# Two-layer network with delta-rule, attention, recurrent mixers, feed-forward and routed experts

A Trainium2 kernel in Tile, and a series of changes to it. Each change is traced through the code, then its result is given.

The kernel carries 256 tokens of width 1024 in `self.x` through `mixer_ab`, a dense feed-forward, `mixer_cd` and a top-2 mixture of eight experts, and `final` writes the normed result. Weights stream by DMA into rotating `raw` slots, and `split` turns them into F32R `hi` and `lo` tiles for the products of `mm3` in PSUM. In `mixer_ab` a chain of Python generators, `filler`, is advanced by `pump` so that projections and attention fill the gaps of the triangular solve. The scalar and vector engines evacuate PSUM, and the framework derives all semaphores from tile accesses. Pools on the left and right side of SBUF are opened and closed by phase, and a tile waits until its slot and its bytes are released.

## The inputs

The reference program's inputs, by name, type and shape:

~~~text
x: float32 [1, 256, 1024]
c: float32 [1, 1024]
rel_bias: float32 [32, 8]
ada_w: float32 [2, 1024, 6144]
ada_b: float32 [2, 6144]
norm_mix_w: float32 [2, 1024]
norm_ffn_w: float32 [2, 1024]
final_norm_w: float32 [1024]
ab_w_in: float32 [1, 1024, 2832]
attn_sinks: float32 [1, 8]
dn_conv_w: float32 [1, 4, 1536]
dn_a_log: float32 [1, 8]
dn_dt_bias: float32 [1, 8]
dn_norm_w: float32 [1, 64]
ab_w_out: float32 [1, 1024, 1024]
ffn_w_gate: float32 [1, 1024, 2816]
ffn_w_up: float32 [1, 1024, 2816]
ffn_w_down: float32 [1, 2816, 1024]
cd_w_in: float32 [1, 1024, 3584]
lru_conv_w: float32 [1, 4, 1024]
lru_conv_b: float32 [1, 1024]
lru_gate_a_w: float32 [1, 8, 128, 128]
lru_gate_a_b: float32 [1, 1024]
lru_gate_x_w: float32 [1, 8, 128, 128]
lru_gate_x_b: float32 [1, 1024]
lru_lambda: float32 [1, 1024]
sconv_w: float32 [1, 3, 512]
cd_w_out: float32 [1, 1536, 1024]
moe_router_w: float32 [1, 1024, 8]
moe_router_b: float32 [1, 8]
moe_w_gate: float32 [1, 8, 1024, 3584]
moe_w_up: float32 [1, 8, 1024, 3584]
moe_w_down: float32 [1, 8, 3584, 1024]
~~~

## The kernel

This version passes the check below. Parts that the changes do not touch are left out, as marked.

~~~python
import itertools
from contextlib import ExitStack
import numpy as np
import concourse.bass as bass
import concourse.tile as tile
from concourse import mybir
F32 = mybir.dt.float32
F32R = mybir.dt.float32r
BF16 = mybir.dt.bfloat16
I32 = mybir.dt.int32
AF = mybir.ActivationFunctionType
ALU = mybir.AluOpType
AX = mybir.AxisListType
PSUM = bass.MemoryType.PSUM
P = 128
T = 256
D = 1024
EPS = 1e-6
FF = 2816
FFE = 3584
NE = 8
NCH = FFE // 512
COLS = dict(c=8, ada=96, nm=16, nf=16, dnc=48, lcw=32, lcb=8, gab=8, gxb=8, lam=8, scw=12)
# ... lines 24 to 27 left out
NCOL = _o
CONSTS = dict(ident=128, bones=128, tri64=128, stri=128, id64=64, mneg=64, m8d=64, mb8=64, mb16=64,
# ... lines 30 to 34 left out
NCONST = _o
# ... lines 36 to 41 left out
    def put(name, a):
        out[:, KOFF[name][0]:KOFF[name][1]] = a
# ... lines 44 to 64 left out
def layout(i):
    f = {k: np.asarray(v) for k, v in i.items()}
    A = {}
# ... lines 68 to 116 left out
class K:
    def __init__(self, tc, A, out, dbg=None):
        self.tc, self.nc, self.A, self.out, self.dbg = tc, tc.nc, A, out, dbg or {}
    def dump(self, name, ap):
        if name in self.dbg:
            self.nc.gpsimd.dma_start(self.dbg[name], ap)
    def col(self, name, i, n=1):
        o = COFF[name][0] + i
        return self.colp[:, o:o + n]
    def kc(self, name):
        return self.konst[:, KOFF[name][0]:KOFF[name][1]]
    def raw(self, src):
        self.nraw = (self.nraw + 1) % (self.n1 + self.n2)
        t = (self.rawp if self.nraw < self.n1 else self.rawp2).tile([P, 2048], F32, name="raw")
        a, b = src.shape[1:]
        self.nc.sync.dma_start(t[:, :a * b], src.rearrange("p a b -> p (a b)"))
        return t[:, :a * b].rearrange("p (a b) -> p a b", a=a)
    def split(self, src):
        a, b = src.shape[1:]
        self.nhl = (self.nhl + 1) % (self.m1 + self.m2)
        pool = self.hlp if self.nhl < self.m1 else self.hlp2
        hi = pool.tile([P, 1024], F32R, name="hi")
        lo = pool.tile([P, 1024], F32R, name="lo")
        hv = hi[:, :a * b].rearrange("p (a b) -> p a b", a=a)
        lv = lo[:, :a * b].rearrange("p (a b) -> p a b", a=a)
        self.nc.scalar.copy(hv, src)
        self.nc.vector.tensor_tensor(lv, src, hv.bitcast(F32), op=ALU.subtract)
        return hv, lv
    def halves(self, src, by):
        r = self.raw(src)
        n = src.shape[1 if by == 'k' else 2] // 2
        for s in range(2):
            hs = slice(s * n, s * n + n)
            yield s, self.split(r[:, hs] if by == 'k' else r[:, :, hs])
# ... lines 151 to 156 left out
    def ada_col(self, l, j, dst, plus1):
        nc = self.nc
        for u in range(4):
            raw = self.raw(self.A['adaw'][l * 24 + j * 4 + u])
            for h in range(2):
                q = 2 * u + h
                junk = self.ap.tile([P, D], BF16, name="ajunk", bufs=1)
                nc.vector.scalar_tensor_tensor(junk, raw[:, h], 1.0, self.crow, op0=ALU.mult, op1=ALU.mult,
                                               accum_out=dst[:, q:q + 1])
        nc.vector.tensor_tensor(dst, dst, self.col('ada', l * 48 + j * 8, 8), op=ALU.add)
        if plus1 is not None:
            nc.vector.scalar_tensor_tensor(dst, dst, 1.0, plus1, op0=ALU.add, op1=ALU.mult)
    def ada_row(self, l, j, dst, plus1=None, v=None):
        nc = self.nc
        if v is None:
            v = self.ap.tile([P, 8], F32, name="vcol", bufs=2)
        self.ada_col(l, j, v, plus1)
        for h in range(2):
            ps = self.psm.tile([P, 4, P], F32, name="ms")
# ... lines 176 to 180 left out
    def rstd(self, pool, junk_tag="cv"):
        nc = self.nc
        ss = pool.tile([P, 4], F32, name="ss")
        for t in range(2):
            for h in range(2):
                hs = slice(h * 512, h * 512 + 512)
                junk = pool.tile([P, 512], F32, name="junk", tag=junk_tag, bufs=2)
                nc.scalar.activation(junk, self.x[:, t, hs], AF.Square, accum_out=ss[:, 2 * t + h:2 * t + h + 1])
        r = pool.tile([P, 2], F32, name="rstd")
        nc.vector.tensor_tensor(r, ss[:, 0:4:2], ss[:, 1:4:2], op=ALU.add)
        nc.scalar.activation(r, r, AF.Sqrt, bias=self.eps, scale=1.0 / D)
        nc.vector.reciprocal(r, r)
        return r
    def norm_T(self, pool, Acol, shcol, tags=("kbe", "kdec"), busy=False):
        nc = self.nc
        r = self.rstd(pool)
        xs = [pool.tile([P, D], F32, name=f"xs{t}", tag=tg) for t, tg in enumerate(tags)]
# ... lines 198 to 204 left out
        hi = self.xtp.tile([P, 8, T], F32R, name="xhi", tag="xhi")
        lo = self.xtp.tile([P, 8, T], F32R, name="xlo", tag="xlo")
        for k in range(8):
            ps = self.psp.tile([P, T], F32, name="cb", bufs=4)
            for t in range(2):
                nc.tensor.transpose(ps[:, t * P:(t + 1) * P], xs[t][:, k * P:(k + 1) * P], self.kc('ident'))
            fk = pool.tile([P, T], F32, name="fk", tag="Ub", bufs=2)
# ... lines 212 to 215 left out
    def proj_chan(self, units, xT, sink):
        for u, src in enumerate(units):
            ps = self.psp.tile([P, 2, T], F32, name="pj", bufs=3)
            for s, (hv, lv) in self.halves(src, 'c'):
                for k in range(8):
                    self.mm3(ps[:, s], (hv[:, k], lv[:, k]), (xT[0][:, k], xT[1][:, k]), k == 0, k == 7)
                if s == 1:
                    sink(u, ps)
                yield
    def residual(self, ps, t, h, grow, pool):
        nc = self.nc
        hs = slice(h * 512, h * 512 + 512)
        tmp = pool.tile([P, 512], F32, name="rtmp", tag="Ub", bufs=2)
        nc.vector.tensor_tensor(tmp, ps, grow[:, hs], op=ALU.mult)
        nc.vector.tensor_tensor(self.x[:, t, hs], self.x[:, t, hs], tmp, op=ALU.add)
    def softplus_small(self, pool, y, shape, tag):
        nc = self.nc
        a, e, z, q = (pool.tile(shape, F32, name=tag + n) for n in 'aezq')
# ... lines 234 to 246 left out
    def mixer_ab(self, xT, wk, fill):
# ... lines 248 to 252 left out
        def cb():
            return self.psp.tile([P, 8, 64], F32, name="cb", bufs=4)
        def flat(ap):
            return ap.rearrange("p g c -> p (g c)")
        def conv_in(b, w0, tag, nrm):
            cv = wk.tile([P, 4, T], F32, name="cv", tag=tag, bufs=2 if tag == "cv" else 1)
            ss = []
            def sink(u, ps):
                pad = wk.tile([P, 2, 259], F32, name="cpad", bufs=2)
                nc.gpsimd.memset(pad[:, :, 0:3], 0.0)
                nc.scalar.copy(pad[:, :, 3:], ps)
                us = slice(2 * u, 2 * u + 2)
                for s in range(2):
                    q = 2 * u + s
                    def w(tap):
                        return self.col('dnc', tap * 12 + w0 * 4 + q)
                    nc.scalar.activation(cv[:, q], ps[:, s], AF.Copy, scale=w(3))
                    for tap in range(3):
                        nc.vector.scalar_tensor_tensor(cv[:, q], pad[:, s, tap:tap + T], w(tap), cv[:, q],
                                                       op0=ALU.mult, op1=ALU.add)
                nc.scalar.activation(cv[:, us], cv[:, us], AF.Silu)
                if nrm is not None:
                    sq = wk.tile([P, 2, T], F32, name="sq", tag="sq", bufs=2)
                    nc.scalar.activation(sq, cv[:, us], AF.Square)
                    if u == 0:
                        ss.append(cb())
                    sf = flat(ss[0])
                    for t in range(2):
                        for s in range(2):
                            o = t * 8 + (2 * u + s) * 2
                            nc.tensor.matmul(sf[:, o:o + 2], sq[:, s, t * P:(t + 1) * P], bones[:, 0:P:64],
                                             start=True, stop=True)
                    if u == 1:
                        nc.scalar.activation(nrm, sf[:, 0:16], AF.Sqrt, bias=self.eps)
                        nc.vector.reciprocal(nrm, nrm)
            return cv, self.proj_chan([A['abw'][1 + 2 * b + v] for v in range(2)], xT, sink)
        va = wk.tile([P, 2, P], F32, name="va")
        ab = wk.tile([P, 2, 16], F32, name="ab")
        kaT = wk.tile([P, T], F32, name="kaT")
        def small():
            hv, lv = self.split(self.raw(A['abs']))
            ps = self.psp.tile([P, 512], F32, name="pj", bufs=3)
            for k in range(8):
                self.mm3(ps[:, 0:T], (hv[:, k], lv[:, k]), (xT[0][:, k], xT[1][:, k]), k == 0, k == 7)
            abT = wk.tile([16, T], F32, name="abT", tag="Y", bufs=2)
            nc.scalar.copy(abT, ps[0:16, 0:T])
            pt = cb()
            for t in range(2):
                nc.tensor.transpose(flat(pt)[:, t * 16:t * 16 + 16], abT[:, t * P:(t + 1) * P], ident[0:16, 0:16])
            nc.vector.tensor_copy(ab.rearrange("p t h -> p (t h)"), flat(pt)[:, 0:32])
        def kv_sink(u, ps):
            nc.scalar.copy(kaT, ps[:, 0])
            vT = wk.tile([P, T], F32, name="vT", tag="Y", bufs=2)
            nc.scalar.copy(vT, ps[:, 1])
            pt = cb()
            for t in range(2):
                nc.tensor.transpose(flat(pt)[:, t * P:(t + 1) * P], vT[:, t * P:(t + 1) * P], ident)
            nc.scalar.copy(va.rearrange("p t c -> p (t c)"), flat(pt)[:, 0:T])
        rk = wk.tile([P, 16], F32, name="rk")
        rq = wk.tile([P, 16], F32, name="rq")
        kn, gk = conv_in(0, 1, "kn", rk)
        small()
        for _ in gk:
            pass
        for _ in self.proj_chan([A['abw'][0]], xT, kv_sink):
            pass
        qn, gq = conv_in(1, 0, "qn", rq)
        vc, gv = conv_in(2, 2, "cv", None)
        qaT = wk.tile([P, 4, T], F32, name="qaT", tag="DB")
        def qa_sink(u, ps):
            nc.scalar.copy(qaT[:, 2 * u:2 * u + 2], ps)
        gw = wk.tile([P, 2, 8, 64], F32, name="gw")
        def gate_proj():
            pgt = [self.psp.tile([P, 512], F32, name="pj", bufs=3) for t in range(2)]
            for u in range(2):
                for s, (hv, lv) in self.halves(A['abg'][u], 'k'):
                    for kk in range(2):
                        k = u * 4 + s * 2 + kk
                        for t in range(2):
                            ts_ = slice(t * P, (t + 1) * P)
                            self.mm3(pgt[t], (xT[0][:, k, ts_], xT[1][:, k, ts_]), (hv[:, kk], lv[:, kk]), k == 0, k == 7)
                    if k == 7:
                        for t in range(2):
                            nc.scalar.activation(gw[:, t].rearrange("p h d -> p (h d)"), pgt[t], AF.Silu)
                        nc.vector.tensor_tensor(gw, gw, self.rowp[:, None, None, 32:96].to_broadcast([P, 2, 8, 64]),
                                                op=ALU.mult)
                    yield
        oT = []
        def attention():
            rsum, mx8, neg, es = (wk.tile([P, 2, 8], F32, name=n) for n in ("rsum", "mx8", "neg", "es"))
            sinks = self.rowp[:, 0:8]
            bias = []
            for kv in range(2):
                for i2 in range(2):
                    bias.append(wk.tile([P, 2, T], F32, name=f"bias{kv}", tag=("sq", "cpad")[kv], bufs=2))
                    nc.scalar.dma_start(bias[-1], A['bias'][:, kv * 4 + i2 * 2:kv * 4 + i2 * 2 + 2])
            oT.append(self.xtp.tile([P, 8, T], F32R, name="ohi", tag="xhi"))
            oT.append(self.xtp.tile([P, 8, T], F32R, name="olo", tag="xlo"))
            rounds = [(kv, t) for kv in range(2) for t in range(2)]
            pms = {}
            def scores(kv, t):
# ... lines 354 to 357 left out
                pm = pms[kv, t] = wk.tile([P, 4, nk], F32, name="pm", tag=f"pm{t}")
                for i2 in range(0, 4, 2):
                    lg = self.psp.tile([P, 2, nk], F32, name="pj", bufs=3)
# ... lines 361 to 378 left out
            def values(kv, t):
                e = slice(kv * 64, kv * 64 + 64)
                pm = pms.pop((kv, t))
                pT = wk.tile([P, 2, 4, P], F32, name="pT", bufs=1)
                for s in range(t + 1):
                    pp = self.psp.tile([P, 4, P], F32, name="pj", bufs=3)
                    for i in range(4):
                        nc.tensor.transpose(pp[:, i], pm[:, i, s * P:(s + 1) * P], ident)
                    nc.scalar.copy(pT[:, s], pp)
                po = self.psp.tile([P, 4, P], F32, name="pj", bufs=3)
                for i in range(4):
                    for s in range(t + 1):
                        nc.tensor.matmul(po[e, i], va[:, s, e], pT[:, s, i], start=s == 0, stop=s == t)
                ts_ = slice(t * P, (t + 1) * P)
                nc.scalar.copy(oT[0][e, 0:4, ts_], po[e])
                nc.vector.tensor_tensor(oT[1][e, 0:4, ts_], po[e], oT[0][e, 0:4, ts_].bitcast(F32), op=ALU.subtract)
# ... lines 395 to 401 left out
        filler = itertools.chain(gq, gv, self.proj_chan([A['abw'][7 + v] for v in range(2)], xT, qa_sink), gate_proj(), attention())
        def pump(n):
            for _ in range(n):
                next(filler, None)
        beta = wk.tile([P, 2, 8], F32, name="beta")
        nc.scalar.activation(beta, ab[:, :, 0:8], AF.Sigmoid)
        y = wk.tile([P, 2, 8], F32, name="ydt")
        nc.vector.tensor_tensor(y, ab[:, :, 8:16], self.rowp[:, None, 16:24].to_broadcast([P, 2, 8]), op=ALU.add)
        sp = self.softplus_small(wk, y, [P, 2, 8], "sg")
        ea = wk.tile([P, 8], F32, name="ea")
        nc.scalar.activation(ea, self.rowp[:, 8:16], AF.Exp)
        g = wk.tile([P, 2, 8], F32, name="g")
        nc.vector.scalar_tensor_tensor(g, sp, -1.0, ea[:, None, :].to_broadcast([P, 2, 8]),
                                       op0=ALU.mult, op1=ALU.mult)
        pg = self.psp.tile([P, 512], F32, name="cb", bufs=4)
# ... lines 417 to 423 left out
        gc = wk.tile([P, 16], F32, name="gc")
        gl = wk.tile([P, 48], F32, name="gl")
# ... lines 426 to 428 left out
        egl = wk.tile([P, 48], F32, name="egl")
        nc.scalar.activation(egl, gl, AF.Exp)
        eg = wk.tile([P, 16], F32, name="eg")
        nc.scalar.activation(eg, gc, AF.Exp)
        bf = beta.rearrange("p t h -> p (t h)")
        beg = wk.tile([P, 16], F32, name="beg")
# ... lines 435 to 438 left out
        DT = wk.tile(M4, F32, name="DT")
        DB = wk.tile(M4, F32, name="DB", tag="DB")
        for hh in range(2):
            E = wk.tile(H3, F32, name="E", tag="E", bufs=2)
# ... lines 443 to 448 left out
        def row(v, hh):
            E = wk.tile(H3, F32, name="E", tag="E", bufs=2)
# ... lines 451 to 454 left out
        brk = wk.tile([P, 16], F32, name="brk")
# ... lines 456 to 472 left out
        U = wk.tile(M4, F32, name="U", tag="U")
# ... lines 474 to 476 left out
        UD = wk.tile(W8, F32, name="UD", tag="S", bufs=4)
        LB = wk.tile([P, 16, 8, 8], F32, name="LB", tag="DB")
        for hh in range(2):
            tm = wk.tile(H3, F32, name="tmpm", tag="E", bufs=2)
# ... lines 481 to 483 left out
            E8 = wk.tile([P, 8, 8, 8], F32, name="E8", tag="E", bufs=2)
            nc.vector.tensor_tensor(E8, UD[:, gs, None, :].to_broadcast([P, 8, 8, 8]),
                                    kc('id8')[:, None, :, None].to_broadcast([P, 8, 8, 8]), op=ALU.mult)
            pl = cb()
            nc.tensor.matmul(flat(pl), self.b8, E8.rearrange("p g c j -> p (g c j)"), start=True, stop=True)
            nc.scalar.copy(LB[:, gs].rearrange("p g c j -> p (g c j)"), flat(pl))
        TT8 = wk.tile(W8, F32, name="TT8", tag="S", bufs=4)
        nc.gpsimd.tensor_copy(TT8, kc('id8')[:, None, :].to_broadcast(W8))
        pr = wk.tile([P, 16, 8], F32, name="pr8")
        rd = wk.tile([P, 16], F32, name="rd8")
        pump(4)
        for st in range(1, 8):
            nc.vector.tensor_tensor(pr[:, :, :st], TT8[:, :, 0:st], LB[:, :, 0:st, st], op=ALU.mult)
            nc.vector.tensor_reduce(rd, pr[:, :, :st], axis=AX.X, op=ALU.add)
            nc.vector.tensor_tensor(TT8[:, :, st], TT8[:, :, st], rd, op=ALU.subtract)
        Tm = wk.tile(M4, F32, name="Tm", tag="Tm")
        TT = wk.tile(M4, F32, name="TT")
        Tm, TT = [Tm[:, h] for h in range(2)], [TT[:, h] for h in range(2)]
        G4 = [P, 8, 8, 8]
        mx = kc('mexp').rearrange("p (b c) -> p b c", c=8)[:, None].to_broadcast(G4)
        for h in range(2):
            nc.vector.tensor_tensor(TT[h].rearrange("p g (b c) -> p g b c", c=8),
                                    TT8[:, h * 8:h * 8 + 8, None, :].to_broadcast(G4), mx, op=ALU.mult)
            pt = cb()
            for gi in range(8):
                for j in range(2):
                    r = slice(j * 64, j * 64 + 64)
                    nc.tensor.matmul(pt[r, gi], TT[h][r, gi], kc('id64')[r], start=True, stop=True)
            nc.scalar.copy(Tm[h], pt)
            pump(1)
        def blockmm(dst, a, b):
            for gi in range(8):
                for j in range(2):
                    r = slice(j * 64, j * 64 + 64)
                    nc.tensor.matmul(dst[r, gi], a[r, gi], b[r, gi], start=True, stop=True)
        for b, mname in ((8, 'mb8'), (16, 'mb16')):
            Ys = []
            for h in range(2):
                Ub = wk.tile(H3, F32, name="Ub", tag="Ub", bufs=2)
                nc.gpsimd.tensor_tensor(Ub, U[:, h], kc(mname)[:, None, :].to_broadcast(H3), op=ALU.mult)
                Y = wk.tile(H3, F32, name="Y", tag="Y", bufs=2)
                py = cb()
                blockmm(py, Ub, Tm[h])
                nc.scalar.copy(Y, py)
                pump(1)
                Ys.append(Y)
            for h in range(2):
                Y = Ys[h]
                p1 = cb()
                blockmm(p1, TT[h], Y)
                pump(1)
                p2 = cb()
                blockmm(p2, Y, TT[h])
                nc.vector.tensor_tensor(Tm[h], Tm[h], p1, op=ALU.subtract)
                nc.vector.tensor_tensor(TT[h], TT[h], p2, op=ALU.subtract)
        Ys = []
        for h in range(2):
            py = cb()
            Y = wk.tile([P, 8, 32], F32, name="Y", tag="Y", bufs=2)
            for gi in range(8):
                for j in range(2):
                    a, z = slice(j * 64, j * 64 + 32), slice(j * 64 + 32, j * 64 + 64)
                    nc.tensor.matmul(py[z, gi, 0:32], U[a, h, gi, 32:64], Tm[h][a, gi, 0:32], start=True, stop=True,
                                     tile_position=(j * 64, j * 64 + 32))
            for j in range(2):
# ... lines 549 to 551 left out
            pump(1)
        pump(4)
        for h in range(2):
            p2 = cb()
            Y = Ys[h]
# ... lines 557 to 564 left out
        self.dump('TT', TT[0])
        def turn(src, dsts):
            for t in range(2):
                kt = cb()
# ... lines 569 to 574 left out
        kbe = wk.tile([P, 2, 4, P], F32, name="kbe")
        kdec = wk.tile([P, 2, 4, P], F32, name="kdec")
        turn(kn, ((kbe, beg), (kdec, egl)))
        QK = wk.tile(M4, F32, name="QK")
        egq = wk.tile([P, 16], F32, name="egq")
# ... lines 580 to 585 left out
        vb = wk.tile([P, 2, 4, P], F32, name="vb", tag="cv", bufs=2)
        turn(vc, ((vb, bf),))
        u = wk.tile(M4, F32, name="u", tag="U")
        wT = wk.tile(M4, F32, name="wT", tag="Tm")
# ... lines 590 to 603 left out
        o = wk.tile([P, 2, 2, 4, 64], F32, name="o", tag="kn")
        Sd = None
        for n in range(4):
# ... lines 607 to 610 left out
            else:
                vnt = wk.tile([P, 2, 4, 64], F32, name="vn", tag="Ub", bufs=2)
# ... lines 613 to 619 left out
            if n < 3:
# ... lines 621 to 625 left out
                Sn = wk.tile([P, 4, 64], F32, name="S", tag="S", bufs=4)
# ... lines 627 to 638 left out
            if n < 3:
                S = Sn
                if n < 2:
                    t1, j1 = divmod(n + 1, 2)
                    Sd = wk.tile([P, 4, 64], F32, name="Sd", tag="S", bufs=4)
# ... lines 644 to 658 left out
            if n:
                nc.vector.tensor_tensor(of, of, po2[r], op=ALU.add)
            else:
                nc.vector.tensor_copy(of, po2[r])
            pump(1)
        self.dump('o', o)
        pump(100)
        nl = wk.tile([P, 8], F32, name="nl")
        nc.vector.tensor_scalar(nl, self.col('lam', 0, 8), -1.0, None, op0=ALU.mult)
        nc.vector.tensor_scalar(self.sp4, self.softplus_small(wk, nl, [P, 8], "sl"), 4.0, None, op0=ALU.mult)
        oThi, oTlo = oT
        for t in range(2):
            ot = o[:, t].rearrange("p e q d -> p (e q) d")
            sq = wk.tile([P, 8, 64], F32, name="osq", tag="Y", bufs=2)
            nc.vector.tensor_tensor(sq, ot, ot, op=ALU.mult)
            ss = wk.tile([P, 8], F32, name="oss", bufs=2)
# ... lines 675 to 679 left out
            ps = self.psp.tile([P, 4, P], F32, name="cb", bufs=4)
# ... lines 681 to 688 left out
    def out_proj(self, name, nblk, oT, grow, wk):
        accs = [self.psp.tile([P, 512], F32, name="cb", bufs=4) for _ in range(4)]
        def part(k, t, h, hv, lv):
            ts_ = slice(t * P, (t + 1) * P)
            hs = slice(h * 512, h * 512 + 512)
            self.mm3(accs[t * 2 + h], (oT[0][:, k, ts_], oT[1][:, k, ts_]), (hv[:, 0, hs], lv[:, 0, hs]),
                     k == 0, k == nblk * 2 - 1)
        for b in range(nblk - 1):
            for kk, (hv, lv) in self.halves(self.A[name][b], 'k'):
                for t in range(2):
                    for h in range(2):
                        part(b * 2 + kk, t, h, hv, lv)
        ws = list(self.halves(self.A[name][nblk - 1], 'k'))
        for t in range(2):
            for h in range(2):
                for kk, (hv, lv) in ws:
                    part(nblk * 2 - 2 + kk, t, h, hv, lv)
                self.residual(accs[t * 2 + h], t, h, grow, wk)
    def ffn(self, xT, g2, wk, fill):
        nc, A, tc = self.nc, self.A, self.tc
        with tc.tile_pool(name="psg", bufs=3, space=PSUM, reuse_waits="tile") as psg, \
                tc.tile_pool(name="psd", bufs=1, space=PSUM, reuse_waits="tile") as psd:
            accs = [psd.tile([P, 512], F32, name=f"dn{i}") for i in range(4)]
            pend = None
            def down(hT, src, s):
                dn = self.split(src)
                for t in range(2):
# ... lines 716 to 720 left out
            for c in range(11):
                gu = [self.raw(A['fgu'][c, g]) for g in range(2)]
                rd = self.raw(A['fdn'][c])
                for s in range(2):
                    ps = psg.tile([P, 2, T], F32, name="gu")
# ... lines 726 to 730 left out
                    hs_ = wk.tile([P, T], F32, name="hs", bufs=2)
                    nc.scalar.activation(hs_, ps[:, 0], AF.Silu)
                    hf = wk.tile([P, T], F32, name="hf", bufs=2)
                    nc.vector.tensor_tensor(hf, hs_, ps[:, 1], op=ALU.mult)
                    hh = wk.tile([P, T], F32R, name="hhi", bufs=2)
                    hl = wk.tile([P, T], F32R, name="hlo", bufs=2)
# ... lines 737 to 748 left out
    def mixer_cd(self, xT, wk):
        nc, A = self.nc, self.A
        oh = self.xtp.tile([P, 12, T], F32R, name="ohi")
        ol = self.xtp.tile([P, 12, T], F32R, name="olo")
        xc = wk.tile([P, 8, T], F32, name="xc")
        tt = wk.tile([P, 8, T], F32, name="lt", tag="lt")
        ii = wk.tile([P, 8, T], F32, name="li", tag="li")
# ... lines 756 to 759 left out
        def padded(name, n):
            t = wk.tile([P, 2, n + T], F32, name=name, tag="pad", bufs=2)
# ... lines 762 to 764 left out
        def xc_sink(u, ps):
            if u % 2 == 0:
                for n in ('lga', 'lgx'):
                    gws[n] = wk.tile([P, 4, P], F32, name=n)
# ... lines 769 to 779 left out
            pr = self.psp.tile([P, 2, T], F32, name="cb", bufs=4)
            pi = self.psp.tile([P, 2, T], F32, name="cb", bufs=4)
# ... lines 782 to 795 left out
        for u in range(4):
            us = slice(2 * u, 2 * u + 2)
            aa = wk.tile(W2, F32, name="la", bufs=2)
# ... lines 799 to 812 left out
        bd = wk.tile([P, 4, T], F32, name="bd", tag="cv", bufs=2)
        cd = wk.tile([P, 4, T], F32, name="cdt", tag="cv", bufs=2)
        run(8, 2, lambda u, ps: nc.scalar.copy(bd[:, 2 * u:2 * u + 2], ps))
        run(10, 2, lambda u, ps: nc.scalar.copy(cd[:, 2 * u:2 * u + 2], ps))
        def hd_sink(u, ps):
            pad = padded("spad", 2)
            nc.vector.tensor_tensor(pad[:, :, 2:], cd[:, 2 * u:2 * u + 2], ps, op=ALU.mult)
            sc = wk.tile([P, 2, T], F32, name="sc", tag="gy", bufs=2)
# ... lines 821 to 829 left out
        def yc_sink(u, ps):
            gy = wk.tile([P, 2, T], F32, name="gy", tag="gy", bufs=2)
# ... lines 832 to 837 left out
    def route_weights(self, pool):
        nc = self.nc
        self.rw = pool.tile([P, 8, 8], F32, name="rw")
        nc.scalar.dma_start(self.rw, self.A['rw'])
        self.arw = pool.tile([P, 8, 8], F32, name="arw")
        nc.vector.tensor_tensor(self.arw, self.rw, self.A2c[:, :, None].to_broadcast([P, 8, 8]), op=ALU.mult)
        ps = self.psm.tile([P, 512], F32, name="ms")
        for k in range(8):
            nc.tensor.matmul(ps[:, 0:8], self.sh2c[:, k:k + 1].to_broadcast([P, P]), self.rw[:, k], start=k == 0, stop=k == 7)
        self.lb = pool.tile([P, 8], F32, name="lb")
        nc.vector.tensor_tensor(self.lb, ps[:, 0:8], self.rowp[:, 24:32], op=ALU.add)
    def route(self, wk, psg):
        nc, kc = self.nc, self.kc
        S = [P, 2, 8]
        rw, arw, lb = self.rw, self.arw, self.lb
        hT = [wk.tile([P, 8, P], F32, name="hT", tag="xeh", bufs=2) for _ in range(2)]
        pl = self.psp.tile([P, 512], F32, name="ms")
        for t in range(2):
            for h in range(2):
                ps = psg.tile([P, 4, P], F32, name="gu")
                for kk in range(4):
                    nc.tensor.transpose(ps[:, kk], self.x[:, t, (4 * h + kk) * P:(4 * h + kk + 1) * P], kc('ident'))
                hv = hT[t][:, 4 * h:4 * h + 4]
                if h:
                    nc.scalar.copy(hv, ps)
                else:
                    nc.vector.tensor_copy(hv, ps)
                for kk in range(4):
                    k = 4 * h + kk
                    nc.tensor.matmul(pl[:, t * 8:t * 8 + 8], hT[t][:, k], arw[:, k],
                                     start=k == 0, stop=k == 7)
        r = self.rstd(wk, "h")
        self.hn = self.mp.tile([P, 2, D], F32, name="hn")
        for t in range(2):
            for h in range(2):
                hs = slice(h * 512, h * 512 + 512)
                nc.scalar.activation(self.hn[:, t, hs], self.x[:, t, hs], AF.Copy, scale=r[:, t:t + 1])
        self.table(AF.Exp, r[:, 0:1])
        lg = wk.tile(S, F32, name="lg")
# ... lines 877 to 879 left out
        m = wk.tile([P, 2, 2], F32, name="m12")
        sel = wk.tile([P, 2, 2, 8], F32, name="sel")
        cand = lg
        for i in range(2):
            nc.vector.tensor_reduce(m[:, i], cand, axis=AX.X, op=ALU.max)
            sc = wk.tile(S, F32, name="score")
            nc.vector.tensor_tensor(sc, cand, m[:, i, :, None].to_broadcast(S), op=ALU.is_equal)
            nc.vector.tensor_tensor(sc, sc, rev, op=ALU.mult)
            ix = wk.tile([P, 2], F32, name="ix")
            nc.vector.tensor_reduce(ix, sc, axis=AX.X, op=ALU.max)
            nc.vector.tensor_tensor(sel[:, i], rev, ix[:, :, None].to_broadcast(S), op=ALU.is_equal)
            if i == 0:
                cand = wk.tile(S, F32, name="cand")
                nc.vector.scalar_tensor_tensor(cand, sel[:, 0], -3.0e38, lg, op0=ALU.mult, op1=ALU.add)
        mask = self.mp.tile(S, F32, name="mask")
        nc.vector.tensor_tensor(mask, sel[:, 0], sel[:, 1], op=ALU.add)
        ps = self.psp.tile([P, 512], F32, name="ms")
        nc.tensor.matmul(ps[:, 0:16], kc('stri'), mask.rearrange("p t e -> p (t e)"), start=True, stop=True)
        nc.tensor.matmul(ps[:, 16:32], kc('ones'), mask.rearrange("p t e -> p (t e)"), start=True, stop=True)
        pos = self.mp.tile(S, F32, name="pos")
        nc.vector.tensor_copy(pos, ps[:, 0:16].rearrange("p (t e) -> p t e", t=2))
        tot = wk.tile(S, F32, name="tot")
# ... lines 902 to 905 left out
        e = wk.tile([P, 2], F32, name="e2")
        nc.vector.tensor_tensor(e, m[:, 1], m[:, 0], op=ALU.subtract)
        nc.scalar.activation(e, e, AF.Exp)
        w = wk.tile([P, 2], F32, name="w1")
# ... lines 910 to 912 left out
        gate = self.mp.tile(S, F32, name="gate")
# ... lines 914 to 916 left out
        cnt = self.mp.tile([P, 9], F32, name="cnt")
        nc.vector.tensor_tensor(cnt[:, 0:8], tot[:, 0], tot[:, 1], op=ALU.add)
        nc.vector.tensor_reduce(cnt[:, 8:9], cnt[:, 0:8], axis=AX.X, op=ALU.max)
        cnti = self.mp.tile([P, 9], I32, name="cnti")
        nc.vector.tensor_copy(cnti, cnt)
        self.gate, self.cnti = gate, cnti
    def onehot(self, wk, e, base, name="po"):
        nc = self.nc
        po = wk.tile([P, 2, P], F32, name=name, bufs=2 if name == "po" else 1)
        sl = self.kc('slot')
        pos = self.pos
        if base:
            pos = wk.tile([P, 2, 8], F32, name="posb")
# ... lines 930 to 934 left out
    def slots(self, po, e):
        nc = self.nc
        ps = self.psp.tile([P, 512], F32, name="ms")
        for t in range(2):
            nc.tensor.transpose(ps[:, t * P:(t + 1) * P], po[:, t], self.kc('ident'))
        for t in range(2):
            nc.tensor.matmul(ps[:, 256:257], po[:, t], self.gate[:, t, e:e + 1], start=t == 0, stop=t == 1)
        return ps
    def gather(self, wk, po, evac):
        nc = self.nc
        for k4 in range(2):
            ps = self.psp.tile([P, 4, P], F32, name="ms")
            for k in range(4):
                for t in range(2):
                    nc.tensor.matmul(ps[:, k], self.hn[:, t, (k4 * 4 + k) * P:(k4 * 4 + k + 1) * P], po[:, t],
                                     start=t == 0, stop=t == 1)
            evac(k4, ps)
    def expert_in(self, wk, e):
        nc = self.nc
        po = self.onehot(wk, e, 0) if e else self.po0
        xh = wk.tile([P, 8, P], F32R, name="xeh", bufs=2)
        xl = wk.tile([P, 8, P], F32R, name="xel", bufs=2)
        def evac(k4, p):
            ks = slice(k4 * 4, k4 * 4 + 4)
            nc.scalar.copy(xh[:, ks], p)
            nc.vector.tensor_tensor(xl[:, ks], p, xh[:, ks].bitcast(F32), op=ALU.subtract)
        def evac0(k4, p):
            for k in range(4):
                kk = k4 * 4 + k
                a, b = self.A2c[:, kk:kk + 1], self.sh2c[:, kk:kk + 1]
                f = wk.tile([P, P], F32, name="xf", tag="sg", bufs=2)
                nc.scalar.activation(xh[:, kk], p[:, k], AF.Identity, scale=a, bias=b)
                nc.vector.tensor_scalar(f, p[:, k], a, b, op0=ALU.mult, op1=ALU.add)
                nc.vector.tensor_tensor(xl[:, kk], f, xh[:, kk].bitcast(F32), op=ALU.subtract)
        self.gather(wk, po, evac if e else evac0)
        if e == 0:
            for t in range(2):
                for row, op in ((self.A2, ALU.mult), (self.sh2, ALU.add)):
                    for h in range(2):
                        hs = slice(h * 512, h * 512 + 512)
                        nc.vector.tensor_tensor(self.hn[:, t, hs], self.hn[:, t, hs], row[:, hs], op=op)
        ps = self.slots(po, e)
        pT = wk.tile([P, T], F32R, name="poT", bufs=2)
        nc.scalar.copy(pT, ps[:, 0:T])
        gs = wk.tile([P, 1], F32, name="gs", bufs=2)
        nc.vector.tensor_copy(gs, ps[:, 256:257])
        return xh, xl, pT, gs
    def moe(self, wk, psg, psd):
# ... lines 983 to 985 left out
        X = {0: self.expert_in(wk, 0)}
        acc = {}
        st = {}
        def proj(name, e, c):
            ps = psg.tile([P, 512], F32, name="gu")
# ... lines 991 to 997 left out
        def hidden(i, pg, pu):
            s = wk.tile([P, 512], F32, name="sg", bufs=2)
            nc.scalar.activation(s, pg, AF.Silu)
            h = wk.tile([P, 512], F32, name="h", bufs=2)
            nc.vector.tensor_tensor(h, s, pu, op=ALU.mult)
            st[i] = h
        def turn(i):
            h = st[i]
            ps = self.psp.tile([P, 4, P], F32, name="ms")
            for q in range(4):
                nc.tensor.transpose(ps[:, q], h[:, q * P:(q + 1) * P], ident)
            hh = wk.tile([P, 4, P], F32R, name="hh", bufs=2)
            hl = wk.tile([P, 4, P], F32R, name="hl", bufs=2)
# ... lines 1011 to 1013 left out
        def down(i):
            e, c = chunks[i]
            hh, hl = st.pop(i)
            if c == 0:
                acc[e] = [psd.tile([P, 512], F32, name=f"dn{h}") for h in range(2)]
# ... lines 1019 to 1032 left out
        def scatter(e):
            xh, xl, pT, gs = X.pop(e)
            for h in range(2):
                hs = slice(h * 512, h * 512 + 512)
                y = wk.tile([P, 512], F32, name="y", bufs=1)
                nc.vector.scalar_tensor_tensor(y, acc[e][h], gs, self.g2[:, hs], op0=ALU.mult, op1=ALU.mult)
                yh = wk.tile([P, 512], F32R, name="yh", bufs=1)
                yl = wk.tile([P, 512], F32R, name="yl", bufs=1)
                nc.scalar.copy(yh, y)
                nc.vector.tensor_tensor(yl, y, yh.bitcast(F32), op=ALU.subtract)
                for t in range(2):
                    ts_ = slice(t * P, (t + 1) * P)
                    ps = self.psp.tile([P, 512], F32, name="ms")
# ... lines 1046 to 1062 left out
    def overflow(self, wk, psg, psd):
        nc, A, tc = self.nc, self.A, self.tc
        ident = self.kc('ident')
        top = nc.values_load(self.cnti[0:1, 8:9], min_val=0, max_val=T)
        with tc.If(top > P):
            for e in range(NE):
                cnt = nc.values_load(self.cnti[0:1, e:e + 1], min_val=0, max_val=T)
                with tc.If(cnt > P):
                    po = self.onehot(wk, e, P)
                    ps = self.slots(po, e)
                    pT = wk.tile([P, T], F32, name="opT", tag="poT", bufs=2)
                    nc.scalar.copy(pT, ps[:, 0:T])
                    gs = wk.tile([P, 1], F32, name="ogs", tag="gs", bufs=2)
                    nc.vector.tensor_copy(gs, ps[:, 256:257])
                    xe = wk.tile([P, 8, P], F32, name="oxe", tag="xeh", bufs=2)
                    self.gather(wk, po, lambda k4, p: nc.vector.tensor_copy(xe[:, k4 * 4:k4 * 4 + 4], p))
                    ya = wk.tile([P, D], F32, name="oya", tag="xel", bufs=2)
                    nc.vector.memset(ya, 0.0)
                    with tc.For_i(0, NCH, 1) as c:
                        hg = []
                        for name in ('mg', 'mu'):
                            p = psg.tile([P, 512], F32, name="gu")
                            for a in range(2):
                                w = self.raw(A[name][e, bass.ds(c, 1), a].rearrange("c p k f -> p (c k) f"))
                                for k in range(4):
                                    nc.tensor.matmul(p, xe[:, a * 4 + k], w[:, k], start=a + k == 0, stop=a * 4 + k == 7)
                            hg.append(p)
                        s = wk.tile([P, 512], F32, name="osg", tag="sg", bufs=2)
                        nc.scalar.activation(s, hg[0], AF.Silu)
                        h = wk.tile([P, 512], F32, name="oh", tag="h", bufs=2)
                        nc.vector.tensor_tensor(h, s, hg[1], op=ALU.mult)
                        p = self.psp.tile([P, 4, P], F32, name="ms")
                        for q in range(4):
                            nc.tensor.transpose(p[:, q], h[:, q * P:(q + 1) * P], ident)
                        hT = wk.tile([P, 4, P], F32, name="ohT", tag="hh", bufs=2)
                        nc.vector.tensor_copy(hT, p)
                        dn = [psd.tile([P, 512], F32, name=f"dn{i}") for i in range(2)]
                        for a in range(2):
                            w = self.raw(A['md'][e, bass.ds(c, 1), a].rearrange("c p k f -> p (c k) f"))
                            for q in range(2):
                                for i in range(2):
                                    nc.tensor.matmul(dn[i], hT[:, a * 2 + q], w[:, q, i * 512:i * 512 + 512],
                                                     start=a + q == 0, stop=a + q == 2)
                        for i in range(2):
                            hs = slice(i * 512, i * 512 + 512)
                            nc.vector.tensor_tensor(ya[:, hs], ya[:, hs], dn[i], op=ALU.add)
                    for i in range(2):
                        hs = slice(i * 512, i * 512 + 512)
                        nc.vector.scalar_tensor_tensor(ya[:, hs], ya[:, hs], gs, self.g2[:, hs], op0=ALU.mult, op1=ALU.mult)
                        for t in range(2):
                            p = self.psp.tile([P, 512], F32, name="ms")
                            nc.tensor.matmul(p, pT[:, t * P:(t + 1) * P], ya[:, hs], start=True, stop=True)
                            nc.vector.tensor_tensor(self.x[:, t, hs], self.x[:, t, hs], p, op=ALU.add)
    def final(self, wk):
        nc = self.nc
        fw = wk.tile([P, D], F32, name="fw")
        nc.scalar.dma_start(fw, self.A['fnw'].to_broadcast([P, D]))
        r = self.rstd(wk, "junk")
        xf = wk.tile([P, 2, D], F32, name="xf")
        for t in range(2):
            nc.vector.tensor_tensor(xf[:, t], self.x[:, t], fw, op=ALU.mult)
        for t in range(2):
            for h in range(2):
                hs = slice(h * 512, h * 512 + 512)
                o = wk.tile([P, 512], F32, name="ofin", bufs=4)
                if h:
                    nc.scalar.activation(o, xf[:, t, hs], AF.Copy, scale=r[:, t:t + 1])
                else:
                    nc.vector.tensor_scalar(o, xf[:, t, hs], r[:, t:t + 1], None, op0=ALU.mult)
                nc.sync.dma_start(self.out[t * P:(t + 1) * P, hs], o)
    def go(self, stop=None):
        tc, nc, A = self.tc, self.nc, self.A
        es = ExitStack()
        with es:
            cp = es.enter_context(tc.tile_pool(name="cp", bufs=1))
            self.nraw, self.n1, self.n2 = -1, 5, 0
            self.nhl, self.m1, self.m2 = -1, 4, 0
            self.rawp = es.enter_context(tc.tile_pool(name="rawp", bufs=5))
            self.hlp = es.enter_context(tc.tile_pool(name="hlp", bufs=4))
            self.aps = es.enter_context(ExitStack())
            self.ap = self.aps.enter_context(tc.tile_pool(name="adap", bufs=1))
            self.x = cp.tile([P, 2, D], F32, name="x")
            self.colp = cp.tile([P, NCOL], F32, name="colp")
            self.konst = cp.tile([P, NCONST], F32, name="konst")
            self.rowp = cp.tile([P, 96], F32, name="rowp")
            self.crow = self.ap.tile([P, D], F32, name="crow")
            nc.scalar.dma_start(self.crow, A['crow'].to_broadcast([P, D]))
            nc.scalar.dma_start(self.x, A['x'])
            nc.scalar.dma_start(self.colp, A['colp'])
            nc.scalar.dma_start(self.konst, A['konst'])
            nc.scalar.dma_start(self.rowp, A['rowp'].to_broadcast([P, 96]))
            nc.scalar.activation(self.crow, self.crow, AF.Silu)
            self.dum = cp.tile([P, 1], F32, name="dum")
            self.one = cp.tile([P, 1], F32, name="one")
            nc.vector.memset(self.one, 1.0)
            self.sp4 = cp.tile([P, 8], F32, name="sp4")
            self.eps = cp.tile([P, 1], F32, name="eps")
# ... lines 1160 to 1162 left out
    def body(self, es, cp, stop):
        tc, nc, A = self.tc, self.nc, self.A
        g1 = cp.tile([P, D], F32, name="grow", bufs=2)
        Ac = cp.tile([P, 8], F32, name="Ac", bufs=2)
        shc = cp.tile([P, 8], F32, name="shc", bufs=2)
        with tc.tile_pool(name="xtp", bufs=1, reuse_waits="tile") as self.xtp, tc.tile_pool(name="psm", bufs=1, space=PSUM) as self.psm:
            with tc.tile_pool(name="wk", bufs=1, reuse_waits="tile") as wk, \
                    tc.tile_pool(name="psp", bufs=3, space=PSUM, reuse_waits="tile") as self.psp:
                Ac2 = cp.tile([P, 8], F32, name="Ac", bufs=2)
                shc2 = cp.tile([P, 8], F32, name="shc", bufs=2)
# ... lines 1173 to 1175 left out
                def fill():
                    self.ada_row(0, 2, g1)
                    self.ada_col(0, 4, Ac2, self.col('nf', 0, 8))
                    self.ada_col(0, 3, shc2, None)
                oT = self.mixer_ab(xT, wk, fill)
                self.out_proj('abo', 4, oT, g1, wk)
                self.dump('x1', self.x)
                if stop == 'ab':
                    return
                xT = self.norm_T(wk, Ac2, shc2)
            cpm = es.enter_context(tc.tile_pool(name="cpm", bufs=1, side="right", reuse_waits="tile"))
            cp2s = ExitStack()
            cp2 = cp2s.enter_context(tc.tile_pool(name="cp2", bufs=1, side="right", reuse_waits="tile"))
            self.n2, self.m2 = 4, 4
            with tc.tile_pool(name="rawpf", bufs=self.n2, side="right", reuse_waits="tile") as self.rawp2, \
                    tc.tile_pool(name="hlpf", bufs=self.m2, side="right", reuse_waits="tile") as self.hlp2, tc.tile_pool(name="wkf", bufs=1, reuse_waits="tile") as wk:
                g2 = cp.tile([P, D], F32, name="grow", bufs=2)
                g1b = cp.tile([P, D], F32, name="grow", bufs=2)
                Ac = cp.tile([P, 8], F32, name="Ac", bufs=2)
                shc = cp.tile([P, 8], F32, name="shc", bufs=2)
                self.A2 = cp2.tile([P, D], F32, name="A2")
                self.sh2 = cp2.tile([P, D], F32, name="sh2")
                self.A2c = cp2.tile([P, 8], F32, name="A2c")
                self.sh2c = cp2.tile([P, 8], F32, name="sh2c")
                self.g2 = cpm.tile([P, D], F32, name="g2m")
                fill = {1: lambda: self.ada_row(0, 5, g2), 3: lambda: self.ada_col(1, 1, Ac, self.col('nm', 8, 8)),
# ... lines 1202 to 1204 left out
                        10: lambda: self.ada_row(1, 5, self.g2)}
                self.ffn(xT, g2, wk, fill)
                self.n2, self.m2 = 0, 0
                self.dump('x2', self.x)
                if stop == 'ffn':
                    return
        self.aps.close()
        with tc.tile_pool(name="xtp", bufs=1, reuse_waits="tile") as self.xtp, tc.tile_pool(name="psm", bufs=1, space=PSUM) as self.psm, \
                tc.tile_pool(name="wk", bufs=1, reuse_waits="tile") as wk, \
                tc.tile_pool(name="psp", bufs=3, space=PSUM, reuse_waits="tile") as self.psp:
            xT = self.norm_T(wk, Ac, shc, ("lt", "li"))
            oT = self.mixer_cd(xT, wk)
            self.route_weights(cp2)
            self.out_proj('cdo', 6, oT, g1b, wk)
# ... lines 1219 to 1221 left out
        with tc.tile_pool(name="mp", bufs=1, reuse_waits="tile") as self.mp, tc.tile_pool(name="psp2", bufs=2, space=PSUM, reuse_waits="tile") as self.psp, \
                tc.tile_pool(name="psg2", bufs=4, space=PSUM, reuse_waits="tile") as psg, tc.tile_pool(name="psd2", bufs=1, space=PSUM, reuse_waits="tile") as psd:
            self.n2, self.m2 = 4, 2
            with tc.tile_pool(name="rawp2", bufs=self.n2, reuse_waits="tile") as self.rawp2, \
                    tc.tile_pool(name="hlp2", bufs=self.m2, reuse_waits="tile") as self.hlp2:
                with tc.tile_pool(name="wkm", bufs=1, reuse_waits="tile") as wk:
                    self.route(wk, psg)
                    self.moe(wk, psg, psd)
                    self.overflow(wk, psg, psd)
                    self.dump('x4', self.x)
            cp2s.close()
            with tc.tile_pool(name="wkz", bufs=1, reuse_waits="tile") as wk:
                self.final(wk)
def build(tc, A, out):
    K(tc, A, out).go()
def kernel(**inputs):
# ... lines 1238 to 1241 left out
    for name, a in layout(inputs).items():
        arrays["in_" + name] = a
        A[name] = nc.dram_tensor("in_" + name, a.shape, mybir.dt.from_np(a.dtype), kind="ExternalInput").ap()
    out = nc.dram_tensor("out", (T, D), F32, kind="ExternalOutput").ap()
# ... lines 1246 to 1250 left out
~~~

## The check

Each version is built for the chip and then run in the instruction-level simulator with its race detector on. The run must end, and the outputs must be finite and agree with the reference within bounds. A version can fail by a data race (a PSUM bank conflict among them), a semaphore race, a deadlock, NaN or inf, wrong values, a read of memory that it has not written, or a refusal by the build. The simulator fills memory that was never written with NaN and refuses most reads of bytes that still belong to an earlier tile. Tile gives a tile its slot at its first write; tiles of one tag take their slots in the order in which the code first writes them, while other ready work may be reordered; a deadlock over slots is found when the kernel is built.

## Change 1, to the kernel above

~~~diff
--- before.py
+++ after.py
@@ -20,6 +20,7 @@
 FFE = 3584
 NE = 8
 NCH = FFE // 512
+PV = [6, 1, 1, 1, 1, 4, 1]
 COLS = dict(c=8, ada=96, nm=16, nf=16, dnc=48, lcw=32, lcb=8, gab=8, gxb=8, lam=8, scw=12)
 COFF, _o = {}, 0
 for _k, _n in COLS.items():
@@ -140,7 +141,11 @@
         hv = hi[:, :a * b].rearrange("p (a b) -> p a b", a=a)
         lv = lo[:, :a * b].rearrange("p (a b) -> p a b", a=a)
         self.nc.scalar.copy(hv, src)
-        self.nc.vector.tensor_tensor(lv, src, hv.bitcast(F32), op=ALU.subtract)
+        n = 2 if self.fine else 1
+        h = a // n if a > 1 else b // n
+        for i in range(n):
+            z = (slice(None), slice(i * h, i * h + h)) if a > 1 else (slice(None), slice(None), slice(i * h, i * h + h))
+            self.nc.vector.tensor_tensor(lv[z], src[z], hv[z].bitcast(F32), op=ALU.subtract)
         return hv, lv
     def halves(self, src, by):
         r = self.raw(src)
@@ -302,7 +307,7 @@
             nc.vector.tensor_copy(ab.rearrange("p t h -> p (t h)"), flat(pt)[:, 0:32])
         def kv_sink(u, ps):
             nc.scalar.copy(kaT, ps[:, 0])
-            vT = wk.tile([P, T], F32, name="vT", tag="Y", bufs=2)
+            vT = wk.tile([P, T], F32, name="vT", tag="pm0")
             nc.scalar.copy(vT, ps[:, 1])
             pt = cb()
             for t in range(2):
@@ -313,8 +318,6 @@
         kn, gk = conv_in(0, 1, "kn", rk)
         small()
         for _ in gk:
-            pass
-        for _ in self.proj_chan([A['abw'][0]], xT, kv_sink):
             pass
         qn, gq = conv_in(1, 0, "qn", rq)
         vc, gv = conv_in(2, 2, "cv", None)
@@ -399,7 +402,8 @@
                 if i:
                     values(*rounds[i - 1])
                     yield
-        filler = itertools.chain(gq, gv, self.proj_chan([A['abw'][7 + v] for v in range(2)], xT, qa_sink), gate_proj(), attention())
+        filler = itertools.chain(gq, gv, self.proj_chan([A['abw'][0]], xT, kv_sink),
+                                 self.proj_chan([A['abw'][7 + v] for v in range(2)], xT, qa_sink), gate_proj(), attention())
         def pump(n):
             for _ in range(n):
                 next(filler, None)
@@ -489,13 +493,12 @@
             nc.scalar.copy(LB[:, gs].rearrange("p g c j -> p (g c j)"), flat(pl))
         TT8 = wk.tile(W8, F32, name="TT8", tag="S", bufs=4)
         nc.gpsimd.tensor_copy(TT8, kc('id8')[:, None, :].to_broadcast(W8))
-        pr = wk.tile([P, 16, 8], F32, name="pr8")
-        rd = wk.tile([P, 16], F32, name="rd8")
-        pump(4)
-        for st in range(1, 8):
-            nc.vector.tensor_tensor(pr[:, :, :st], TT8[:, :, 0:st], LB[:, :, 0:st, st], op=ALU.mult)
-            nc.vector.tensor_reduce(rd, pr[:, :, :st], axis=AX.X, op=ALU.add)
-            nc.vector.tensor_tensor(TT8[:, :, st], TT8[:, :, st], rd, op=ALU.subtract)
+        pr = wk.tile(W8, F32, name="pr8")
+        for j in range(7):
+            nc.vector.tensor_tensor(pr[:, :, j + 1:], LB[:, :, j, j + 1:],
+                                    TT8[:, :, j:j + 1].to_broadcast([P, 16, 7 - j]), op=ALU.mult)
+            nc.vector.tensor_tensor(TT8[:, :, j + 1:], TT8[:, :, j + 1:], pr[:, :, j + 1:], op=ALU.subtract)
+        pump(PV[0])
         Tm = wk.tile(M4, F32, name="Tm", tag="Tm")
         TT = wk.tile(M4, F32, name="TT")
         Tm, TT = [Tm[:, h] for h in range(2)], [TT[:, h] for h in range(2)]
@@ -510,7 +513,7 @@
                     r = slice(j * 64, j * 64 + 64)
                     nc.tensor.matmul(pt[r, gi], TT[h][r, gi], kc('id64')[r], start=True, stop=True)
             nc.scalar.copy(Tm[h], pt)
-            pump(1)
+            pump(PV[1])
         def blockmm(dst, a, b):
             for gi in range(8):
                 for j in range(2):
@@ -525,13 +528,13 @@
                 py = cb()
                 blockmm(py, Ub, Tm[h])
                 nc.scalar.copy(Y, py)
-                pump(1)
+                pump(PV[2])
                 Ys.append(Y)
             for h in range(2):
                 Y = Ys[h]
                 p1 = cb()
                 blockmm(p1, TT[h], Y)
-                pump(1)
+                pump(PV[3])
                 p2 = cb()
                 blockmm(p2, Y, TT[h])
                 nc.vector.tensor_tensor(Tm[h], Tm[h], p1, op=ALU.subtract)
@@ -549,8 +552,8 @@
                 z = slice(j * 64 + 32, j * 64 + 64)
                 nc.scalar.copy(Y[z], py[z, :, 0:32])
             Ys.append(Y)
-            pump(1)
-        pump(4)
+            pump(PV[4])
+        pump(PV[5])
         for h in range(2):
             p2 = cb()
             Y = Ys[h]
@@ -660,7 +663,7 @@
                 nc.vector.tensor_tensor(of, of, po2[r], op=ALU.add)
             else:
                 nc.vector.tensor_copy(of, po2[r])
-            pump(1)
+            pump(PV[6])
         self.dump('o', o)
         pump(100)
         nl = wk.tile([P, 8], F32, name="nl")
@@ -1137,6 +1140,7 @@
             cp = es.enter_context(tc.tile_pool(name="cp", bufs=1))
             self.nraw, self.n1, self.n2 = -1, 5, 0
             self.nhl, self.m1, self.m2 = -1, 4, 0
+            self.fine = True
             self.rawp = es.enter_context(tc.tile_pool(name="rawp", bufs=5))
             self.hlp = es.enter_context(tc.tile_pool(name="hlp", bufs=4))
             self.aps = es.enter_context(ExitStack())
@@ -1178,6 +1182,7 @@
                     self.ada_col(0, 4, Ac2, self.col('nf', 0, 8))
                     self.ada_col(0, 3, shc2, None)
                 oT = self.mixer_ab(xT, wk, fill)
+                self.fine = False
                 self.out_proj('abo', 4, oT, g1, wk)
                 self.dump('x1', self.x)
                 if stop == 'ab':
@@ -1221,9 +1226,8 @@
                 return
         with tc.tile_pool(name="mp", bufs=1, reuse_waits="tile") as self.mp, tc.tile_pool(name="psp2", bufs=2, space=PSUM, reuse_waits="tile") as self.psp, \
                 tc.tile_pool(name="psg2", bufs=4, space=PSUM, reuse_waits="tile") as psg, tc.tile_pool(name="psd2", bufs=1, space=PSUM, reuse_waits="tile") as psd:
-            self.n2, self.m2 = 4, 2
-            with tc.tile_pool(name="rawp2", bufs=self.n2, reuse_waits="tile") as self.rawp2, \
-                    tc.tile_pool(name="hlp2", bufs=self.m2, reuse_waits="tile") as self.hlp2:
+            self.n2, self.m2 = 6, 0
+            with tc.tile_pool(name="rawp2", bufs=self.n2, reuse_waits="tile") as self.rawp2:
                 with tc.tile_pool(name="wkm", bufs=1, reuse_waits="tile") as wk:
                     self.route(wk, psg)
                     self.moe(wk, psg, psd)
~~~

The change halves split's subtract in mixer_ab, moves the kv_sink projection into filler with vT under pm0, rewrites the TT8 recurrence by columns, names pump counts in PV, and swaps hlp2 for more rawp2 slots. Two things are to be checked: whether vT gets its slot and kaT and va are written before attention reads them, and whether each TT8 column is final when it is multiplied.

`pump(PV[0])` and two `pump(PV[1])` take 6 + 2 = 8 steps, the four of gq and the four of gv. The two `pump(PV[2])` of block 8 take the halves of `A['abw'][0]`, and the second runs `kv_sink`. vT is the first tile written under `pm0`, so the single slot is free. Its readers are two transposes into a `cb` tile, while both `py` tiles have been copied out. `attention()` stands later in `itertools.chain`, so its `pm0` tiles follow vT, and its reads follow the copies into kaT and va.

TT8 starts as id8. Pass j multiplies column j by `LB[:, :, j, j + 1:]` and subtracts only from columns j + 1 to 7. Column j has then had passes 0 to j − 1, and no later pass writes it, so it is final. Seven passes give column 7 its seven terms, and `pr` is read over the slice just written.

The halved subtract covers rows 4 + 4 or 1 + 1. With `m2` = 0 every pair comes from hlp, and hlp2's 16,384 bytes become two `raw` slots.

Verdict: it passes the check.

Result: the version passed the check.

## Change 2, on top of change 1

~~~diff
--- before.py
+++ after.py
@@ -141,11 +141,7 @@
         hv = hi[:, :a * b].rearrange("p (a b) -> p a b", a=a)
         lv = lo[:, :a * b].rearrange("p (a b) -> p a b", a=a)
         self.nc.scalar.copy(hv, src)
-        n = 2 if self.fine else 1
-        h = a // n if a > 1 else b // n
-        for i in range(n):
-            z = (slice(None), slice(i * h, i * h + h)) if a > 1 else (slice(None), slice(None), slice(i * h, i * h + h))
-            self.nc.vector.tensor_tensor(lv[z], src[z], hv[z].bitcast(F32), op=ALU.subtract)
+        self.nc.vector.tensor_tensor(lv, src, hv.bitcast(F32), op=ALU.subtract)
         return hv, lv
     def halves(self, src, by):
         r = self.raw(src)
@@ -307,7 +303,7 @@
             nc.vector.tensor_copy(ab.rearrange("p t h -> p (t h)"), flat(pt)[:, 0:32])
         def kv_sink(u, ps):
             nc.scalar.copy(kaT, ps[:, 0])
-            vT = wk.tile([P, T], F32, name="vT", tag="pm0")
+            vT = wk.tile([P, T], F32, name="vT", tag="Y", bufs=2)
             nc.scalar.copy(vT, ps[:, 1])
             pt = cb()
             for t in range(2):
~~~

The change returns split to a single subtract over the whole of lv and puts vT back under tag Y with two buffers, while kv_sink still runs from filler. Two things are to be checked: whether the subtract writes every element of lv that mm3 reads, and whether a Y slot can come free for vT at the pump where kv_sink runs, given the tiles held in Ys.

`split` writes hv with one `nc.scalar.copy` and lv with one `tensor_tensor` over the same `[:, :a * b]` view, so every element that `mm3` takes is written. `self.fine` is still set but no longer read.

`pump(PV[0])` and two `pump(PV[1])` spend 8 steps, gq's four and gv's four. In block 8 the first `h` loop then pumps one half of `A['abw'][0]` after each Y, and the pump at h = 1 calls `kv_sink`. Tag `Y` has two slots, and both hold the Y tiles of h = 0 and h = 1, which `Ys` keeps for the next loop. vT is third and waits.

The Y of h = 0 comes free only after `blockmm(p1, TT[h], Y)` and `blockmm(p2, Y, TT[h])`. p1 is a `cb` tile, and `kv_sink`'s `pt` is an earlier `cb` tile in the code, so `pt` must be first written before p1. The transposes that write `pt` read vT. So vT waits for Y, Y for p1, p1 for `pt` and `pt` for vT. Free `cb` slots do not break that order, and later work fills `hi` and `raw`.

Verdict: it deadlocks.

Result: the version deadlocked.

~~~text
DeadlockException: Deadlock detected!
Tile vT_1026 (needed by I-1027, InstTensorCopy from kernel.py::307) is waiting for a slot of tag 'Y' of pool 'wk' (bufs=2); all of that tag's slots are held by Y_926, Y_978.
Tile hi_2201 (needed by I-2203, InstTensorCopy from kernel.py::143) is waiting for a slot of tag 'hi' (without tag= or offset=, a tile's tag is its name) of pool 'hlp' (bufs=4); all of that tag's slots are held by hi_2133, hi_2149, hi_2167, hi_2183.
Tile raw_2544 (needed by I-2545, InstDMACopy from kernel.py::133) is waiting for a slot of tag 'raw' (without tag= or offset=, a tile's tag is its name) of pool 'rawp' (bufs=5); all of that tag's slots are held by raw_2199, raw_2233, raw_2392, raw_2394, raw_2396.
If the tiles on a line above must be live at the same time, raise bufs= for their tag or give some of them another tag.
[cut]
~~~

## Change 3, on top of change 1

~~~diff
--- before.py
+++ after.py
@@ -961,21 +961,7 @@
             ks = slice(k4 * 4, k4 * 4 + 4)
             nc.scalar.copy(xh[:, ks], p)
             nc.vector.tensor_tensor(xl[:, ks], p, xh[:, ks].bitcast(F32), op=ALU.subtract)
-        def evac0(k4, p):
-            for k in range(4):
-                kk = k4 * 4 + k
-                a, b = self.A2c[:, kk:kk + 1], self.sh2c[:, kk:kk + 1]
-                f = wk.tile([P, P], F32, name="xf", tag="sg", bufs=2)
-                nc.scalar.activation(xh[:, kk], p[:, k], AF.Identity, scale=a, bias=b)
-                nc.vector.tensor_scalar(f, p[:, k], a, b, op0=ALU.mult, op1=ALU.add)
-                nc.vector.tensor_tensor(xl[:, kk], f, xh[:, kk].bitcast(F32), op=ALU.subtract)
-        self.gather(wk, po, evac if e else evac0)
-        if e == 0:
-            for t in range(2):
-                for row, op in ((self.A2, ALU.mult), (self.sh2, ALU.add)):
-                    for h in range(2):
-                        hs = slice(h * 512, h * 512 + 512)
-                        nc.vector.tensor_tensor(self.hn[:, t, hs], self.hn[:, t, hs], row[:, hs], op=op)
+        self.gather(wk, po, evac)
         ps = self.slots(po, e)
         pT = wk.tile([P, T], F32R, name="poT", bufs=2)
         nc.scalar.copy(pT, ps[:, 0:T])
@@ -1121,17 +1107,11 @@
         fw = wk.tile([P, D], F32, name="fw")
         nc.scalar.dma_start(fw, self.A['fnw'].to_broadcast([P, D]))
         r = self.rstd(wk, "junk")
-        xf = wk.tile([P, 2, D], F32, name="xf")
-        for t in range(2):
-            nc.vector.tensor_tensor(xf[:, t], self.x[:, t], fw, op=ALU.mult)
         for t in range(2):
             for h in range(2):
                 hs = slice(h * 512, h * 512 + 512)
                 o = wk.tile([P, 512], F32, name="ofin", bufs=4)
-                if h:
-                    nc.scalar.activation(o, xf[:, t, hs], AF.Copy, scale=r[:, t:t + 1])
-                else:
-                    nc.vector.tensor_scalar(o, xf[:, t, hs], r[:, t:t + 1], None, op0=ALU.mult)
+                nc.vector.scalar_tensor_tensor(o, self.x[:, t, hs], r[:, t:t + 1], fw[:, hs], op0=ALU.mult, op1=ALU.mult)
                 nc.sync.dma_start(self.out[t * P:(t + 1) * P, hs], o)
     def go(self, stop=None):
         tc, nc, A = self.tc, self.nc, self.A
~~~

The change drops evac0 and the in-place update of hn by A2 and sh2, so all experts use evac, and fuses final's two multiplications into one scalar_tensor_tensor. Two things are to be checked: whether the xh and xl of every expert carry the A2 scale and sh2 shift, and whether each o in final equals x times r times the matching columns of fw.

`route` fills hn by `nc.scalar.activation(self.hn[:, t, hs], self.x[:, t, hs], AF.Copy, scale=r[:, t:t + 1])`, so hn is x times r and nothing more. In the version it starts from, expert 0 got scale A2c and shift sh2c through `evac0`, and then the eight in-place `tensor_tensor` operations put A2 and sh2 into hn for experts 1 to 7. Both are gone. `evac` only copies the gathered columns into xh and puts the rounding remainder into xl. All eight experts therefore receive x times r, without scale or shift. `overflow` gathers from the same bare hn.

Routing still uses arw and lb, which carry A2c and sh2c, so the choice of experts does not make up for this. The gate projection then passes through `AF.Silu`, so the later factors `gs` and `self.g2` cannot restore a missing input scale.

In `final`, `scalar_tensor_tensor` forms x times `r[:, t:t + 1]` and then times `fw[:, hs]`, with x and fw cut by the same `hs`, so that fusion keeps the product. The `self.x` that it reads already holds wrong expert sums, and the output carries wrong values.

Verdict: it gives wrong values.

Result: the version gave wrong values.

~~~text
output 0 (1, 256, 1024): relative error 1.099e-01 (under 2e-2 is asked for); farthest at (0, 0, 531): -10.15036392211914 for 25.472835540771484
~~~
